# A change to a kernel

A Trainium2 kernel in raw Bass. Each change is traced through the code before it is run; then its result is given, and at the end why.

## The inputs

From the reference program:

~~~python
D_MODEL = 1024
BATCH = 1
SEQ = 1024
DEPTH = 1
GRID_W = 64
CTX_LEN = 256
HY_WIDTH = 512
HY_ORDER = 2
HY_COLS = (HY_ORDER + 1) * HY_WIDTH
S5_WIDTH = 512
S5_GROUP = 16
S5_GROUPS = S5_WIDTH // S5_GROUP
S5_STATE = 64
MIX_WIDTH = HY_WIDTH + S5_WIDTH
IN_COLS = HY_COLS + S5_WIDTH
SHORT_CONV = 3
POS_EMB_DIM = 33
FILTER_WIDTH = 64
FILTER_OUT = HY_ORDER * 2 * HY_WIDTH
DECAY_FAST = 0.3
DECAY_SLOW = 1.5
DECAY_TARGET = 1e-2
N_EXPERTS = 16
EXPERT_FF = 2816
CAPACITY_FACTOR = 2
N_MOD = 6
NORM_EPS = 1e-6
kernel_name = "hybrid_hyena_s5_ec_dit_block"
~~~

The reference program's inputs, by name, type and shape:

~~~text
x: float32 [1, 1024, 1024]
c: float32 [1, 1024]
ctx: float32 [1, 256, 1024]
c_ctx: float32 [1024]
mod_w: float32 [1, 1024, 6144]
mod_b: float32 [1, 6144]
norm1_g: float32 [1, 1024]
norm2_g: float32 [1, 1024]
w_in: float32 [1, 1024, 2048]
w_out: float32 [1, 1024, 1024]
conv_w: float32 [1, 3, 1536]
conv_b: float32 [1, 1536]
hy_w1: float32 [1, 33, 64]
hy_b1: float32 [1, 64]
hy_freq: float32 [1, 2, 64]
hy_w2: float32 [1, 64, 64]
hy_b2: float32 [1, 64]
hy_w3: float32 [1, 64, 2048]
hy_b3: float32 [1, 2048]
hy_bias: float32 [1, 2, 512]
s5_lam_re: float32 [1, 2, 32, 64]
s5_lam_im: float32 [1, 2, 32, 64]
s5_log_step: float32 [1, 2, 32]
s5_b_re: float32 [1, 2, 32, 64, 16]
s5_b_im: float32 [1, 2, 32, 64, 16]
s5_c_re: float32 [1, 2, 32, 16, 64]
s5_c_im: float32 [1, 2, 32, 16, 64]
s5_d: float32 [1, 512]
s5_glu_w: float32 [1, 512, 512]
s5_glu_b: float32 [1, 512]
router_w: float32 [1, 1024, 16]
ex_w_gate: float32 [1, 16, 1024, 2816]
ex_w_up: float32 [1, 16, 1024, 2816]
ex_w_down: float32 [1, 16, 2816, 1024]
final_g: float32 [1024]
~~~

## The kernel

This version passes the check below. Parts that the changes do not touch are left out, as marked.

~~~python
import math
from contextlib import ExitStack
import concourse.bass as bass
import numpy as np
from concourse import mybir
F32 = mybir.dt.float32
F32R = mybir.dt.float32r
I32 = mybir.dt.int32
U32 = mybir.dt.uint32
ALU = mybir.AluOpType
ACT = mybir.ActivationFunctionType
AX = mybir.AxisListType
P = 128
D = 1024
SEQ = 1024
CTX = 256
TOK = CTX + SEQ
KD = D // P
GRID = 64
HY = 512
HQ = HY // P
S5W = 512
NG, NP, NH = 32, 64, 16
PAIRS = NG // 2
T = 8
CH = TOK // T
CCH = CTX // T
XCH = SEQ // T
EPS = 1e-6
NE, FF, CAP = 16, 2816, 128
HALF = SEQ // 2
FEATS, FW = 33, 64
ROUND = 12582912.0
TURN = 6.2831845
INV_TURN = 1.0 / (2.0 * math.pi)
NEXP = 2 * (T + 1)
LAGS = (2 * T - 1) * NH
ROWS = {"c": (0, 8), "c_ctx": (8, 8), "norm1": (16, 8), "conv": (24, 36), "conv_b": (60, 12),
        "d": (72, 4), "glu_b": (76, 4), "mod_b": (80, 16)}
NROWS = 96
def shape_constants():
    low = np.arange(HALF // 2, dtype=np.float64)
    f = np.concatenate([low, HALF - 1 - low])
    tp = np.concatenate([np.arange(0, HALF, 2), np.arange(1, HALF, 2)]).astype(np.float64)
    out = {}
    def tiles(m):
        return m.reshape(4, P, -1).transpose(1, 0, 2)
    def blocks(mats):
        a = np.stack([tiles(m) for m in mats], 1)
        return np.ascontiguousarray(a.reshape(P, 4, 4, 4, P).transpose(3, 0, 1, 2, 4)).astype(np.float32)
    def ang(shift):
        return [2 * np.pi * np.outer(2 * tp + par + shift, f + 0.5) / (2 * SEQ) for par in range(2)]
    quarter = [2 * np.pi * np.outer(4 * low + r, low + 0.5) / (2 * SEQ) for r in range(4)]
    cos, sin = ([fn(a) for a in quarter] for fn in (np.cos, np.sin))
    mats = np.stack([sin[0], sin[2], sin[1], sin[3], cos[1], -cos[3], cos[0], cos[2], cos[1], cos[3], sin[1], -sin[3]])
    mats = mats.reshape(2, 6, 2, P, 2, P).transpose(4, 0, 3, 1, 2, 5)
    out["dft_filter"] = np.ascontiguousarray(mats.reshape(4, P, 6, 2, P)).astype(np.float32)
# ... lines 58 to 64 stand in the diff
    omega = 2.0 * np.pi * t / SEQ
    fr = np.linspace(1e-4, bands - 1, bands)
    out["feats_t"] = np.concatenate([tt[None], np.cos(np.outer(fr, omega)), -np.sin(np.outer(fr, omega))]).astype(np.float32)
    deltas = np.abs(np.linspace(math.log(1e-2) / 0.3, math.log(1e-2) / 1.5, HY))
    out["decay"] = np.ascontiguousarray(np.exp(-np.outer(tt, deltas)).reshape(8, P, HY).transpose(1, 0, 2)).astype(np.float32)
    steps = np.concatenate([np.arange(T + 1), np.arange(T, -1, -1), np.arange(CH)])
    out["steps"] = np.tile(steps.astype(np.float32), (P, 1))
    out["identity"] = np.eye(P, dtype=np.float32)
    return out
class Links:
    def __init__(self, eng, sem):
        self.eng, self.sem, self.n = eng, sem, 0
    def __call__(self, ins):
        self.n += 1
        ins.then_inc(self.sem, 1)
        self.eng.wait_ge(self.sem, self.n)
def bcast(ap, shape):
    return ap.unsqueeze(len(shape) - 1).to_broadcast(shape)
class Core:
    def __init__(self, nc, ctx, ins, consts, out):
        self.nc, self.ctx, self.i, self.c, self.out = nc, ctx, ins, consts, out
        self.base = -(-nc.sbuf_base // 32) * 32
        self.arena = ctx.enter_context(nc.sbuf_tensor("arena", [P, 206 * 256], F32))
        self.ps = ctx.enter_context(nc.psum_tensor("psum", [P, 8, 512], F32))
        a = self.arena
        kb = 256
        def at(first, n, start=0):
            return a[:, int((start + first) * kb):int((start + first) * kb) + int(n * kb)]
        self.at = at
        self.greg = at(0, 32)
        self.x2t = at(32, 16).rearrange("p (q t) -> p q t", q=HQ)
        self.v = at(176, 16).rearrange("p (j c) -> p j c", j=8)
        self.x1 = at(0, 16).rearrange("p (j c) -> p j c", j=8)
        self.spec = at(88, 32).rearrange("p (a f c) -> p a f c", a=4, f=4)
        self.ring = at(120, 32).rearrange("p (s n) -> p s n", s=4)
        self.tmp = at(152, 24)
        self.bc = at(176, 20).rearrange("p (b n) -> p b n", b=5)
        small = at(196, 8)
        self.cols = small[:, 0:NROWS]
        self.mod_cols = small[:, 96:128].rearrange("p (j w) -> p j w", w=2)
        self.ident = small[:, 128:256]
        self.ones = small[:, 256:384]
        self.rstd = small[:, 384:400]
        self.inv_col = small[:, 400:404]
        self.scale1 = small[:, 404:420].rearrange("p (w k) -> p w k", w=2)
        self.gate_t = small[:, 420:436]
        self.idx_t = small[:, 436:452].bitcast(I32)
        self.idx_now = small[:, 452:453].bitcast(U32)
        self.inv_row = small[:, 512:1024]
        self.small = small
        self.extra = small[:, 1024:2048]
        s5p = at(204, 2)
        self.steps = s5p[:, 0:NEXP + CH]
        self.tau8, self.r8 = s5p[:, 192:224], s5p[:, 224:256]
        dram = lambda name, *shape: nc.dram_tensor(name, shape, F32).ap()
        self.s5_in, self.s5_out = dram("scratch_s5_in", 4, P, 2048), dram("scratch_s5_out", 4, P, 2048)
        self.s5_local = dram("scratch_s5_local", PAIRS, 32, LAGS)
        self.G1, self.A2, self.SH2, self.G2, self.FG = range(5)
        self.spec_d = dram("scratch_spec", 2, 4, P, 2048)
        self.mod_d = dram("scratch_mod", 4, D)
        self.x1_d, self.x2_d = dram("scratch_x1", P, 8, HY), dram("scratch_x2", P, HQ, SEQ)
        self.z_u = nc.dram_tensor("scratch_u", (S5W, T, CH), F32).ap()
        self.z_y = nc.dram_tensor("scratch_y", (S5W, T, XCH), F32).ap()
        self.h2 = nc.dram_tensor("scratch_h2", (SEQ, D), F32).ap()
        self.moe = nc.dram_tensor("scratch_moe", (SEQ, D), F32).ap()
        self.stage_sems = []
    def over(self, name, first, n, dtype=F32R):
        return self.nc.alloc_sbuf_tensor_at(name, [P, n * 256], dtype, offset=self.base + first * 1024)[:, :]
    def sem(self, name):
        self.stage_sems.append(self.nc.alloc_semaphore(name=name))
        return self.stage_sems[-1]
    def end_stage(self):
        if self.stage_sems:
            self.nc.clear_and_free_semaphores(self.stage_sems)
            self.nc.all_engine_barrier()
        self.stage_sems = []
def prepare(k):
    nc, ps = k.nc, k.ps
    NC = 2 * PAIRS
    QA = 4
    NU, NSLOT = 24, 3
    tt, ts, stt = nc.vector.tensor_tensor, nc.vector.tensor_scalar, nc.vector.scalar_tensor_tensor
    sd = k.greg.rearrange("p (w j c) -> p w j c", w=2, j=8)
    ring = k.at(32, 16).rearrange("p (s n) -> p s n", s=2)
# ... lines 149 to 153 left out
    half = k.at(64, 4).rearrange("p (w c) -> p w c", w=2)
# ... lines 155 to 181 left out
    par = k.extra
    lt = par[:, 0:96]
    dt, xr, tau = par[:, 96:128], par[:, 128:160], par[:, 160:192]
    m2, q0, q1, w0, w1s = (par[:, 192 + 32 * i:224 + 32 * i] for i in range(5))
    cneg = par[:, 512:1024].rearrange("p (c h) -> p c h", c=NC)
    wmod = k.i["mod_w"].rearrange("l (k p) n -> p (l k) n", p=P)
    loaded, ready, turned, silu, colsd, hload, hmm, hready, sine, sload, rload, spread, sturned, bturned, brawd, ctd, bbd = (
        k.sem("a_" + n) for n in ("rows", "const", "turned", "silu", "cols", "hload", "hmm", "hready", "sine", "sload", "rload", "spread",
                                  "sturned", "bturned", "braw", "ct", "bbar"))
    used, ev, tr, rowput, kload, kmm, kf, absd, summed, asum, accd, amm, afree, sdr, own, pown, hybin = (
        k.sem("a_" + n) for n in ("used", "ev", "tr", "rowput", "kload", "kmm", "kf", "abs", "summed", "asum", "acc", "amm", "afree", "sd", "own", "pown", "hyb"))
    aready, adone, cn, otd, epd, bdd, str_, lmm, sev, put_in, put_out, put_lw = (
        k.sem("s_" + n) for n in ("aready", "adone", "cneg", "ot", "ep", "bd", "tr", "lmm", "ev", "put_in", "put_out", "put_lw"))
    dmm, cp, done = (k.sem("d_" + n) for n in ("mm", "cp", "done"))
    wgot = [k.sem(f"a_w{s}") for s in range(NSLOT)]
    biasin = [k.sem(f"a_bias{s}") for s in range(2)]
    dgot = [k.sem(f"d_got{s}") for s in range(2)]
    sput = [k.sem(f"d_put{s}") for s in range(2)]
    row_banks = (6, 0)
    def table(eng, link, out, q, d, cre, cim, first, sign, s0, s1):
        cols = slice(d * PAIRS + QA * q, d * PAIRS + QA * q + QA)
        e = slice(first[d], first[d] + T)
# ... lines 204 to 216 left out
    with nc.Block() as block:
        @block.sync
        def _(sp):
# ... lines 220 to 222 left out
            def unit(u):
                c4, kk = divmod(u, 8)
# ... lines 225 to 235 left out
            def row_out(c4):
                sp.wait_ge(ev, c4 + 1)
                for g in range(4):
                    r, h = divmod(4 * (c4 - 1) + g, 2)
                    sp.dma_start(k.mod_d[r:r + 1, h * 512:h * 512 + 512], mod_rows[32 * g:32 * g + 1, c4 % 2, :]).then_inc(rowput, 16)
            def dft(h):
                if h >= 2:
                    sp.wait_ge(dmm, 3 * (h - 2) + 3)
                sp.dma_start(ring[:, h % 2, 0:1536], k.c["dft_filter"][h % 4].rearrange("p m k n -> p (m k n)")).then_inc(dgot[h % 2], 16)
            def spec_out(i):
                order, g = divmod(i, 2)
                sp.wait_ge(done, 6 * i + 6)
# ... lines 248 to 341 left out
        def _(pe):
            def unit(u):
                c4, kk = divmod(u, 8)
# ... lines 345 to 374 left out
            def step(i):
                h, s = i // 3, i % 6
                pe.wait_ge(dgot[h % 2], 16 * (h // 2 + 1))
                if i >= 3:
                    pe.wait_ge(done, i - 2)
                m = ring[:, h % 2, 0:1536].rearrange("p (m k n) -> p m k n", m=6, k=2)
# ... lines 381 to 388 left out
            def quarter(q):
                pe.wait_ge(afree, q // 2 + 1)
                pe.wait_ge(epd, q + 1)
                for i in range(4):
                    r, d = divmod(i, 2)
# ... lines 394 to 470 left out
            pe.wait_ge(done, 12)
# ... lines 472 to 492 left out
        def _(act):
# ... lines 494 to 513 left out
            def half_of(i):
                act.wait_ge(dmm, i + 1)
                if i >= 6:
                    act.wait_ge(done, i - 5)
                nc.scalar.activation(half[:, (i // 3) % 2, :], ps[:, 1, :], ACT.Copy).then_inc(cp, 1)
            def quarter(q):
                for i in range(4):
                    r, d = divmod(i, 2)
# ... lines 522 to 570 left out
        def _(dve):
            link = Links(dve, own)
# ... lines 573 to 607 left out
            def even(i):
                h = i // 3
                dve.wait_ge(cp, h + 1)
                if h % 2:
                    dve.wait_ge(summed, 8 * (i // 12) + 7)
                tt(even_p[h % 2], ps[:, 0, :], half[:, h % 2, :], ALU.add)
                tt(even_m[h % 2], ps[:, 0, :], half[:, h % 2, :], ALU.subtract).then_inc(done, 1)
                dve.wait_ge(done, i + 1)
            def odd(i):
# ... lines 617 to 621 left out
                if s == 1:
                    tt(o[:, 1, :], b, even_p[0], ALU.add)
                    tt(o[:, 3, :], b, even_p[0], ALU.subtract).then_inc(done, 1)
                elif s == 2:
                    tt(o[:, 1, :], b, even_m[0], ALU.subtract)
                    tt(o[:, 3, :], b, even_m[0], ALU.add).then_inc(done, 1)
                elif s == 4:
                    tt(o[:, 0, :], even_p[1], b, ALU.add)
                    tt(o[:, 2, :], even_p[1], b, ALU.subtract).then_inc(done, 1)
                else:
                    tt(o[:, 0, :], even_m[1], b, ALU.add)
                    tt(o[:, 2, :], even_m[1], b, ALU.subtract).then_inc(done, 1)
                dve.wait_ge(done, i + 1)
# ... lines 635 to 640 left out
            def diagonals(q):
# ... lines 642 to 645 left out
                for w in range(2):
                    p = slice(NP * w, NP * w + NP)
# ... lines 648 to 780 left out
def mix(k):
    nc, ps = k.nc, k.ps
# ... lines 783 to 811 left out
    array = lambda first: k.at(first, 2.5).rearrange("p (c j) -> p c j", j=CH)
    cs = [(array(first), array(first + 2.5)) for first in (0, 5, 10, 170)]
    t3, t4 = array(15), array(17.5)
    t12 = [(array(first), array(first + 2.5)) for first in (20, 122)]
    bu = [(array(first), array(first + 2.5)) for first in (160, 25)]
    turn_t, dec = array(30), array(32.5)
    uc = [k.at(first, 2.5).rearrange("p (g j) -> p g j", j=CH) for first in (156, 192, 165)]
# ... lines 819 to 822 left out
    got = [k.sem(f"p_x{s}") for s in range(NX)]
    wgot = [k.sem(f"p_w{s}") for s in range(NW)]
    uout = [k.sem(f"p_uout{s}") for s in range(3)]
    x1o, x2o = ([k.sem(f"p_{n}out{q}") for q in range(HQ)] for n in ("x1", "x2"))
    ss, mean, root, inv, norm, tr, ev, hhi, hlo = (k.sem("p_" + n) for n in ("ss", "mean", "root", "inv", "norm", "tr", "ev", "hhi", "hlo"))
    mm, mid, conv, own, whi, wlo, vtr, vev, pre = (k.sem("p_" + n) for n in ("mm", "mid", "conv", "own", "whi", "wlo", "vtr", "vev", "pre"))
    tgot, ogot = k.sem("q_in"), k.sem("q_out")
    ugot = [k.sem(f"q_u{b}") for b in range(3)]
    yput = [k.sem(f"q_put{b}") for b in range(2)]
    smm, sev, angs, angc, sins, omm, oev, scand, std = (k.sem("q_" + n) for n in ("smm", "sev", "angs", "angc", "sins", "omm", "oev", "scan", "std"))
    w_in = k.i["w_in"].rearrange("l (k p) n -> p (l k) n", p=P)
    spans = [slice(0, 512), slice(512, 1024), slice(0, CTX)]
    def columns_of(n):
        return slice(n * P - CTX, n * P - CTX + P) if n >= 2 else slice(n * P, n * P + P)
# ... lines 837 to 840 left out
    with nc.Block() as block:
        @block.sync
        def _(sp):
# ... lines 844 to 848 left out
            def weights(n):
                if n >= NW:
                    sp.wait_ge(mm, last_unit[n - NW] + 1)
# ... lines 852 to 867 left out
            def out_tables(q):
                if q:
                    sp.wait_ge(omm, q)
                else:
                    sp.wait_ge(mm, last_unit[2] + 2)
# ... lines 873 to 929 left out
            sp.dma_start(k.ring[:, 0, :], k.c["dft_signal"][0].rearrange("p m k n -> p (m k n)")).then_inc(pre, 16)
# ... lines 931 to 937 left out
        def _(pe):
# ... lines 939 to 945 left out
            def product(i):
# ... lines 947 to 958 left out
                last.then_inc(mm, 1)
# ... lines 960 to 968 left out
            def states(q):
# ... lines 970 to 975 left out
                for c in range(C):
                    d, a = divmod(c, A)
# ... lines 978 to 991 left out
            def outputs(q):
# ... lines 993 to 996 left out
                for w in range(2):
                    for a in range(A):
                        p = slice(NP * w, NP * w + NP)
# ... lines 1000 to 1026 left out
        def _(act):
# ... lines 1028 to 1036 left out
            def scaled(n):
                act.wait_ge(inv, n // 2 + 1)
# ... lines 1039 to 1045 left out
            def high_part(n):
                act.wait_ge(wgot[n % NW], 16 * (n // NW + 1))
                if n >= NW:
                    act.wait_ge(mm, last_unit[n - NW] + 1)
                nc.scalar.activation(whigh[n % NW], wraw[n % NW], ACT.Copy).then_inc(whi, 1)
            def middle(i):
                n, s = units[i]
                c = chunks[n]
                act.wait_ge(mm, i + 1)
# ... lines 1055 to 1059 left out
                elif 11 <= n < 15:
                    act.wait_ge(x2o[n - 11], 16)
                elif n == 15:
# ... lines 1063 to 1072 left out
            def sines(q):
                cos, sin = cs[q % 4]
# ... lines 1075 to 1153 left out
        def _(dve):
            link = Links(dve, own)
# ... lines 1156 to 1159 left out
            def inverses(ch):
                dve.wait_ge(root, ch + 1)
                nc.vector.reciprocal(rstd(ch), rstd(ch)).then_inc(inv, 1)
# ... lines 1163 to 1184 left out
            def inputs(i):
                n, s = units[i]
                dve.wait_ge(mm, i + 1)
# ... lines 1188 to 1193 left out
            def keep(m):
                q, r = divmod(m, 2)
# ... lines 1196 to 1210 left out
            def angles(q):
                cos, sin = cs[q % 4]
                if q == 3:
                    dve.wait_ge(uout[2], 16)
                for d in range(2):
                    cols = slice(d * PAIRS + A * q, d * PAIRS + A * q + A)
# ... lines 1217 to 1224 left out
            def factors(q):
                for d in range(2):
                    cols = slice(d * PAIRS + A * q, d * PAIRS + A * q + A)
                    link(nc.vector.tensor_copy(dec[:, A * d:A * d + A, :], bcast(k.r8[:, cols], [P, A, CH])))
                link(nc.vector.memset(dec[:, :, 0:1], 0.0))
            def turn_in(q):
                cos, sin = cs[q % 4]
                (bre, bim), (t1, t2) = bu[q % 2], t12[q % 2]
                dve.wait_ge(sins, 2 * q + 2)
                dve.wait_ge(sev, C * (q + 1))
                if q >= 2:
                    dve.wait_ge(omm, q - 1)
                if q == 1:
                    dve.wait_ge(mm, last_unit[2] + 2)
                tt(t1, bre, cos, ALU.mult)
                tt(t3, bim, sin, ALU.mult)
                tt(t2, bim, cos, ALU.mult)
                link(tt(t4, bre, sin, ALU.mult))
                tt(t1, t1, t3, ALU.add)
                link(tt(t2, t2, t4, ALU.subtract))
            def scans(q):
                (bre, bim), (t1, t2) = bu[q % 2], t12[q % 2]
                nc.vector.tensor_tensor_scan(flat(bre), flat(dec), flat(t1), 0.0, ALU.mult, ALU.add)
                nc.vector.tensor_tensor_scan(flat(bim), flat(dec), flat(t2), 0.0, ALU.mult, ALU.add).then_inc(scand, 1)
                dve.wait_ge(scand, q + 1)
            def turn_back(q):
                cos, sin = cs[q % 4]
                (bre, bim), (t1, t2) = bu[q % 2], t12[q % 2]
                tt(t1, bre, cos, ALU.mult)
                tt(t3, bim, sin, ALU.mult)
                tt(t2, bre, sin, ALU.mult)
                link(tt(t4, bim, cos, ALU.mult))
                tt(t1, t1, t3, ALU.subtract)
                tt(t2, t2, t4, ALU.add).then_inc(std, 1)
            means(0)
            inverses(0)
            evacuate(0)
            means(1)
            inverses(1)
            evacuate(1)
            evacuate(2)
            low_part(0)
            evacuate(3)
            means(2)
            inverses(2)
            evacuate(4)
            low_part(1)
            unit(0)
            evacuate(5)
            means(3)
            inverses(3)
            low_part(2)
            unit(1)
            evacuate(6)
            evacuate(7)
            means(4)
            inverses(4)
            unit(2)
            evacuate(8)
            evacuate(9)
            angles(0)
            for i in range(3, 8):
                unit(i)
            angles(1)
            unit(8)
            factors(0)
            angles(2)
            unit(9)
            for q in range(NQ):
                i = 8 + 3 * q
                if q == 0:
                    unit(i + 2)
                    turn_in(q)
                    scans(q)
                    turn_back(q)
                else:
                    turn_in(q)
                    unit(i + 1)
                    scans(q)
                    turn_back(q)
                    unit(i + 2)
                if q + 3 < NQ:
                    angles(q + 3)
                if q + 1 < NQ:
                    factors(q + 1)
                unit(i + 3)
            for i in range(33, len(units)):
# ... lines 1312 to 1318 stand in the diff
    u = k.at(160, 16).rearrange("p (w c) -> p w c", w=8)
    ul = k.at(16, 16).rearrange("p (q n) -> p q n", q=4)
# ... lines 1321 to 1327 stand in the diff
    with nc.Block() as block:
        @block.sync
        def _(sp):
# ... lines 1331 to 1337 stand in the diff
            for f in range(1, 4):
                signal(f)
                spectra(0, f)
            sp.dma_start(k.x1, k.x1_d).then_inc(xgot, 16)
            sp.dma_start(k.x2t, k.x2_d).then_inc(xgot, 16)
            for i in range(4):
                sp.wait_ge(mm, i + 1)
                inverse(i)
                if i:
                    sp.wait_ge(done, i)
                    spectra(1, i - 1)
            sp.wait_ge(done, 4)
            spectra(1, 3)
            for par in range(2):
                sp.wait_ge(inv, 4 * par + 4)
                signal(2 * par)
                signal(2 * par + 1)
            sp.wait_ge(fin, 8)
            sp.dma_start(k.yl, k.z_y.rearrange("(q p) t j -> p q (t j)", p=P)).then_inc(ygot, 16)
            for q in range(4):
                sp.dma_start(ul[:, q, :].rearrange("p (t j) -> p t j", t=T), k.z_u[q * P:(q + 1) * P, :, CCH:CH]).then_inc(ygot, 16)
            for i in range(4):
                sp.wait_ge(mm, i + 5)
                inverse(i)
            for n, row in enumerate((k.G1, k.SH2, k.A2, k.G2)):
                sp.dma_start(k.bc[:, row, :], k.mod_d[n:n + 1, :].to_broadcast([P, D])).then_inc(rgot, 16)
            sp.dma_start(k.bc[:, k.FG, :], k.i["final_g"].rearrange("(a n) -> a n", a=1).to_broadcast([P, D])).then_inc(rgot, 16)
            sp.wait_ge(done, 8)
            sp.dma_start(k.wo, k.i["w_out"].rearrange("l (q p) n -> p (l q) n", p=P)).then_inc(wgot, 16)
            sp.dma_start(k.gw, k.i["s5_glu_w"].rearrange("l (q p) n -> p (l q) n", p=P)).then_inc(ggot, 16)
            sp.dma_start(norm2, k.i["norm2_g"].to_broadcast([P, D])).then_inc(rgot, 16)
            sp.wait_ge(ggot, 16)
        @block.tensor
        def _(pe):
            def forward(order, f, mats):
                m = k.ring[:, f, :].rearrange("p (m k n) -> p m k n", m=4, k=4)
                for mat in mats:
# ... lines 1375 to 1396 stand in the diff
                for f in range(4):
# ... lines 1398 to 1404 stand in the diff
                        pe.wait_ge(fin, 8)
# ... lines 1406 to 1428 stand in the diff
                for f in range(4):
                    i = 4 * order + f
                    act.wait_ge(mm, i + 1)
                    if i >= 2:
                        act.wait_ge(done, i - 1)
                    b = bank(order, f)
                    nc.scalar.activation(half[:, f % 2, 0, :], ps[:, b + 1, :], ACT.Copy)
                    nc.scalar.activation(half[:, f % 2, 1, :], ps[:, b + 3, :], ACT.Copy).then_inc(cp, 1)
            for q in range(4):
                act.wait_ge(pre, q + 1)
                nc.scalar.activation(k.yl[:, q, :], k.yl[:, q, :], ACT.Gelu_apprx_tanh).then_inc(gel, 1)
            act.wait_ge(wgot, 16)
            act.wait_ge(inv, 12)
            for kk in (3, 0, 1):
                nc.scalar.activation(k.w_high[kk], k.wo[:, kk, :], ACT.Copy).then_inc(whi, 1)
            for q in range(4):
                act.wait_ge(fin, 13 + q)
                nc.scalar.activation(k.x_high[q], k.x2t[:, q, :], ACT.Copy).then_inc(xhi, 1)
        @block.vector
        def _(dve):
            link = Links(dve, own)
            tt = nc.vector.tensor_tensor
            def combine(order, f):
                i = 4 * order + f
                dve.wait_ge(cp, i + 1)
                dve.wait_ge(sgot[f], 16 * order + 16)
                b = bank(order, f)
                co, so = half[:, f % 2, 0, :], half[:, f % 2, 1, :]
                re, um, reb, umb = (u[:, i, :] for i in range(4))
# ... lines 1458 to 1464 stand in the diff
                    tt(t0, a, kre, ALU.mult)
                    tt(t1, m, kim, ALU.mult)
                    tt(t2, m, kre, ALU.mult)
                    link(tt(t3, a, kim, ALU.mult))
                    tt(a, t0, t1, ALU.add)
# ... lines 1470 to 1481 stand in the diff
                tt(t0, re, um, ALU.add)
                tt(t1, umb, reb, ALU.add)
                tt(t2, re, um, ALU.subtract)
                link(tt(t3, umb, reb, ALU.subtract))
                tt(re, t0, t1, ALU.add)
                tt(um, t2, t3, ALU.add)
                tt(reb, t3, t2, ALU.subtract)
                link(tt(umb, t0, t1, ALU.subtract))
                for a, m in enumerate((re, um, reb, umb)):
                    last = nc.vector.scalar_tensor_tensor(gp[:, a, :], m, root, gm[:, a, :], ALU.mult, ALU.add)
                link(last)
                for a, m in enumerate((re, um, reb, umb)):
                    last = nc.vector.scalar_tensor_tensor(gm[:, a, :], m, -root, gm[:, a, :], ALU.mult, ALU.add)
                last.then_inc(done, 1)
                dve.wait_ge(done, i + 1)
            def gated(n):
                par, tile = divmod(n, 4)
                dve.wait_ge(inv, 9 + n)
                o = k.x2t[:, tile, :].rearrange("p (q e r) -> p r e q", e=2, r=2)[:, par]
                nc.vector.scalar_tensor_tensor(o, ps[:, bank(1, 0) + n % 4, :].rearrange("p (e q) -> p e q", e=2), k.inv_col[:, tile:tile + 1], o, ALU.mult, ALU.mult).then_inc(fin, 1)
            def low_weights(i, kk):
                dve.wait_ge(whi, i + 1)
                tt(k.w_low[kk], k.wo[:, kk, :], k.w_high[kk].bitcast(F32), ALU.subtract).then_inc(wlo, 1)
            def low_rows(q):
                dve.wait_ge(xhi, q + 1)
                tt(k.x_low[q], k.x2t[:, q, :], k.x_high[q].bitcast(F32), ALU.subtract).then_inc(xlo, 1)
            for f in range(4):
                combine(0, f)
            dve.wait_ge(xgot, 32)
            for n in range(8):
                dve.wait_ge(inv, n + 1)
                tt(k.v[:, n, :], ps[:, n % 4, :], k.x1[:, n, :], ALU.mult).then_inc(fin, 1)
            for f in range(4):
                combine(1, f)
            dve.wait_ge(ygot, 80)
            r = ROWS["d"][0]
            for q in range(4):
                nc.vector.scalar_tensor_tensor(k.yl[:, q, :], ul[:, q, :], k.cols[:, r + q:r + q + 1], k.yl[:, q, :], ALU.mult, ALU.add).then_inc(pre, 1)
            for n in range(4):
                gated(n)
            dve.wait_ge(rgot, 96)
            nc.vector.scalar_tensor_tensor(k.bc[:, k.A2, :], k.bc[:, k.A2, :], 1.0, norm2, ALU.add, ALU.mult)
            for i, kk in enumerate((3, 0, 1)):
                low_weights(i, kk)
            gated(4)
            gated(5)
            low_rows(0)
            gated(6)
            low_rows(1)
            gated(7)
            low_rows(2)
            low_rows(3)
def output_and_route(k):
    nc, ps = k.nc, k.ps
    NR = 2 * NE
    yl, gw, wo = k.yl, k.gw, k.wo
    y5 = k.at(56, 16).rearrange("p (q n) -> p q n", q=4)
    sg = k.at(72, 8).rearrange("p (s n) -> p s n", s=4)
    x2 = k.x2v
    x_high, x_low, w_high, w_low = k.x_high, k.x_low, k.w_high, k.w_low
    y_high, y_low = ([k.over(f"g_y{n}{q}", at + 4 * q, 4) for q in range(4)] for n, at in (("high", 16), ("low", 56)))
    h2 = k.at(48, 8).rearrange("p (s n) -> p s n", s=2)
    h2t = k.extra
    free = k.small[:, 512:1024]
    rw = free[:, 0:128].rearrange("p (k e) -> p k e", k=KD)
    lg = free[:, 128:256].rearrange("p (m e) -> p m e", m=8)
    red, sums = free[:, 256:288], free[:, 288:304].rearrange("p (m h) -> p m h", h=2)
    upper = free[:, 304:304 + 4 * NE].rearrange("p (n e) -> p n e", n=4)
    aff = k.at(124, 2)[0:NR, :]
    vals, vrev = (k.at(128 + i, 1)[0:NR, 0:CAP] for i in range(2))
    idx = k.at(130, 1)[0:NR, 0:CAP].bitcast(U32)
    idf, irev = (k.at(131 + i, 1)[0:NR, 0:CAP] for i in range(2))
    column = lambda m: (m % 4) * NR + (m // 4) * NE
    yhi, ylo, whi, wlo = (k.sem("g_" + n) for n in ("yhi", "ylo", "whi", "wlo"))
    mm, sig, fin, got, omm, own, xg = (k.sem("g_" + n) for n in ("mm", "sig", "fin", "got", "omm", "own", "x"))
    rgot, ss, mean, rt, hh, tr, tev, lmm, ex, exd, atr, ftr, spilled, sel_in = (
        k.sem("r_" + n) for n in ("load", "ss", "mean", "sqrt", "h2", "tr", "tev", "lmm", "ex", "exp", "atr", "ftr", "spilled", "sel"))
    put = [k.sem(f"r_put{s}") for s in range(2)]
    with nc.Block() as block:
        @block.sync
        def _(sp):
# ... lines 1563 to 1565 left out
            sp.wait_ge(mm, 8)
# ... lines 1567 to 1581 left out
        def _(act):
            nc.scalar.activation(w_high[2], wo[:, 2, :], ACT.Copy).then_inc(whi, 1)
            r = ROWS["glu_b"][0]
            for n in range(8):
                q, h = divmod(n, 2)
                act.wait_ge(mm, n + 1)
                if n >= 4:
                    act.wait_ge(fin, n - 3)
                nc.scalar.activation(sg[:, n % 4, :], ps[:, n % 4, :], ACT.Sigmoid, bias=k.cols[:, r + q:r + q + 1]).then_inc(sig, 1)
            for q in range(4):
                act.wait_ge(fin, 2 * q + 2)
                nc.scalar.activation(y_high[q], y5[:, q, :], ACT.Copy).then_inc(yhi, 1)
                nc.scalar.activation(w_high[4 + q], wo[:, 4 + q, :], ACT.Copy).then_inc(whi, 1)
            def squares(n):
                m, h = divmod(n, 2)
# ... lines 1597 to 1625 left out
        def _(pe):
            def products(n, tiles):
                m, h = divmod(n, 2)
                t, f = slice(m * P, (m + 1) * P), slice(h * 512, (h + 1) * 512)
                for kk in tiles:
# ... lines 1631 to 1650 left out
            for n in range(8):
                q, h = divmod(n, 2)
# ... lines 1653 to 1656 left out
                last.then_inc(mm, 1)
# ... lines 1658 to 1683 left out
        def _(dve):
            link = Links(dve, own)
            for n in range(8):
                q, h = divmod(n, 2)
# ... lines 1688 to 1690 left out
                nc.vector.tensor_tensor(o, sg[:, n % 4, :].rearrange("p (t j) -> p t j", t=4), a, ALU.mult).then_inc(fin, 1)
# ... lines 1692 to 1695 left out
            def residual(n):
                m, h = divmod(n, 2)
# ... lines 1698 to 1701 left out
                else:
                    dve.wait_ge(fin, 8)
# ... lines 1704 to 1710 left out
            def normed(m):
# ... lines 1712 to 1717 left out
                else:
                    dve.wait_ge(mm, 8)
# ... lines 1720 to 1738 left out
            for i in range(CAP // 8):
                s = slice(8 * i, 8 * i + 8)
# ... lines 1741 to 1750 left out
            nc.vector.tensor_scalar(ib, both[:, 3, 1], float(HALF), None, ALU.add)
            link(nc.vector.tensor_copy(ia, both[:, 2, 0]))
            first = upper[:, 3]
            link(nc.vector.tensor_tensor(first, va, both[:, 1, 1], ALU.is_ge))
            nc.vector.tensor_tensor(k.gate_t, va, both[:, 1, 1], ALU.max)
            link(nc.vector.tensor_tensor(ia, ia, ib, ALU.subtract))
            link(nc.vector.tensor_tensor(ia, ia, first, ALU.mult))
            link(nc.vector.tensor_tensor(ia, ia, ib, ALU.add))
            link(nc.vector.tensor_copy(k.idx_t, ia))
class Weights:
    chunks = [(0, 1024), (1024, 1024), (2048, FF - 2048)]
    NCW = len(chunks)
    FT = FF // P
    KH = KD // 2
    NS, NHI = 6, 3
    DOWN = 4 * NCW
    tiles = [min(4, FF // P - 4 * d) for d in range(-(-FF // 512))]
    UNITS = DOWN + len(tiles)
    def __init__(self, k):
        assert self.UNITS % self.NS == 0 and self.UNITS % self.NHI == 0
        self.raw = [k.over(f"w_raw{s}", 16 * s, 16, F32) for s in range(self.NS)]
        self.got = [k.ctx.enter_context(k.nc.semaphore(f"e_got{s}")) for s in range(self.NS)]
        self.gate_up = [k.i[n].rearrange("l e (k p) f -> l e p k f", p=P) for n in ("ex_w_gate", "ex_w_up")]
        self.down = [k.i["ex_w_down"][:, :, 512 * d:512 * d + P * t, :].rearrange("l e (p f) n -> l e p f n", p=P) for d, t in enumerate(self.tiles)]
    def elements(self, n):
        return self.KH * self.chunks[n // 4][1] if n < self.DOWN else self.tiles[n - self.DOWN] * D
    def load(self, eng, e, n):
# ... lines 1778 to 1783 left out
        else:
            d = n - self.DOWN
            src = self.down[d][0, bass.ds(e, 1)].rearrange("e p f n -> p (e f) n")
            dst = self.raw[s][:, 0:w].rearrange("p (f n) -> p f n", f=self.tiles[d])
        eng.dma_start(dst, src).then_inc(self.got[s], 16)
def experts(k):
    nc, ps = k.nc, k.ps
    wt = k.weights
    chunks, KH, NCW, FT, NS, NHI, UNITS, DOWN, tiles = wt.chunks, wt.KH, wt.NCW, wt.FT, wt.NS, wt.NHI, wt.UNITS, wt.DOWN, wt.tiles
# ... lines 1793 to 1802 left out
    at_cols = lambda c: slice(chunks[c][0], chunks[c][0] + chunks[c][1])
# ... lines 1804 to 1807 left out
    used, hi_done, lo_done, idxr, gat, xtr, xev, silu, amul, atr, ahi, alo, yev, put, spared = (
        k.sem("e_" + n) for n in ("used", "high", "low", "idx", "gather", "xtr", "xev", "silu", "amul", "atr", "ahi", "alo", "yev", "put", "spared"))
    xhi = k.sem("e_xhi")
# ... lines 1811 to 1818 left out
    with nc.Block() as block:
        @block.sync
        def _(sp):
            def loads(e, first):
                for n in range(first, UNITS):
# ... lines 1824 to 1856 left out
        def _(pe):
# ... lines 1858 to 1862 left out
            def transpose_act(e, c):
# ... lines 1864 to 1866 left out
                for d in (2 * c, 2 * c + 1):
                    t = tiles[d]
# ... lines 1869 to 1872 left out
            def products(e, last_e):
                pe.wait_ge(xev, e + 1)
                for n in range(UNITS):
                    pe.wait_ge(lo_done, e * UNITS + n + 1)
                    h, l = high[n % NHI], low[n % NS]
                    if n < DOWN:
# ... lines 1879 to 1881 left out
                        for kl in range(KH):
                            kk = KH * (n % 2) + kl
                            x = slice(kk * P, (kk + 1) * P)
                            for b in range(2):
                                n0, n1 = 512 * b, min(512 * (b + 1), w)
                                f = slice(kl * w + n0, kl * w + n1)
# ... lines 1888 to 1891 left out
                    else:
# ... lines 1893 to 1896 left out
                        for i in range(tiles[d]):
                            f = 4 * d + i
                            a = slice(f * P, (f + 1) * P)
                            for x, m, first in ((at_h, h, True), (at_h, l, False), (at_l, h, False)):
                                for half in range(2):
                                    last = nc.tensor.matmul(ps[:, 6 + half, :], x[:, a], m[:, i * D + half * 512:i * D + (half + 1) * 512],
                                                            start=f == 0 and first, stop=f == FT - 1 and x is at_l)
# ... lines 1904 to 1913 left out
        def _(act):
# ... lines 1915 to 1922 left out
            def step(e, last_e):
                for n in range(UNITS):
                    if n + 2 < UNITS:
                        high_part(e, n + 2)
                    elif not last_e:
# ... lines 1928 to 1945 left out
        def _(dve):
# ... lines 1947 to 1953 left out
            def step(e, last_e):
                for n in range(UNITS):
                    if n + 1 < UNITS:
                        low_part(e, n + 1)
                    elif not last_e:
# ... lines 1959 to 1979 left out
def finish(k):
# ... lines 1981 to 1984 left out
    ss, mean, rt, put, own = (k.sem("z_" + n) for n in ("ss", "mean", "sqrt", "put", "own"))
    outd, got = k.sem("z_out"), [k.sem(f"z_load{m}") for m in range(8)]
    with nc.Block() as block:
# ... lines 1988 to 2005 left out
        def _(dve):
            link = Links(dve, own)
# ... lines 2008 to 2034 left out
def kernel(**inputs):
# ... lines 2036 to 2041 left out
    for name in _INS:
        a = _np.ascontiguousarray(inputs[name])
# ... lines 2044 to 2048 left out
    out = nc.dram_tensor("out", (1, SEQ, D), _mybir.dt.float32, kind="ExternalOutput").ap()
# ... lines 2050 to 2052 left out
~~~

## The check

Each version is built for the chip and then run in the instruction-level simulator with its race detector on. The run must end, and the outputs must be finite and agree with the reference within bounds. A version can fail by a data race, a semaphore race, a deadlock, NaN or inf, wrong values, a read of memory that it has not written, or a refusal by the build. The simulator fills memory that was never written with NaN and refuses most reads of bytes that still belong to an earlier tile. The race detector takes semaphore waits and drains, with what follows from them, as order. Queue order serves between TensorE's matmuls and transposes, except in the row-tile case below; on another engine it does not order a compute instruction's write after an earlier compute instruction's read, whatever the distance. It also counts as data races, when nothing orders them, two engines on one PSUM bank and 32-partition quadrant, reads included; two matmuls from different row tiles of one tiling mode into one bank and quadrant; and two Pool instructions in which different Q7 cores both read or both write the same 16 partitions, the cores being counted from each operand's start partition. A wait on an engine's compute instruction covers its earlier compute instructions. Most reads of SBUF or PSUM bytes last written under another tensor's name are refused, padding included.

## Change 1, to the kernel above

~~~diff
--- before.py
+++ after.py
@@ -58,7 +58,7 @@
     even, odd = ang(0.5)
     out["dft_signal"] = blocks([np.cos(even), np.cos(odd), np.sin(even), np.sin(odd)])
     inv = [fn(a).T / SEQ for a in (even, odd) for fn in (np.cos, np.sin)]
-    out["dft_inverse"] = np.ascontiguousarray(np.stack([m[:HALF // 2].reshape(2, P, HALF).transpose(1, 0, 2) for m in inv])).astype(np.float32)
+    out["dft_inverse"] = np.ascontiguousarray(np.stack([tiles(m)[:, (0, 1, 3), :] for m in inv])).astype(np.float32)
     t = np.concatenate([np.arange(r, SEQ, 4) for r in range(4)])
     tt = np.linspace(0.0, 1.0, SEQ, dtype=np.float32)[t].astype(np.float64)
     bands = (FEATS - 1) // 2
@@ -1312,7 +1312,7 @@
                 unit(i)
 def long_convs(k):
     nc, ps = k.nc, k.ps
-    g = k.at(48, 32).rearrange("p (e a f c) -> p e a f c", e=2, a=4, f=2)
+    g = k.at(48, 32).rearrange("p (w e a c) -> p w e a c", w=2, e=2, a=4)
     tile_of = (0, 2, 1, 3)
     root = math.sqrt(0.5)
     half = k.at(152, 8).rearrange("p (b w c) -> p b w c", b=2, w=2)
@@ -1321,7 +1321,7 @@
     norm2 = k.at(168, 4)
     ring = [k.sem(f"l_ring{s}") for s in range(4)]
     sgot = [k.sem(f"l_spec{f}") for f in range(4)]
-    mm, cp, own, done, inv, fin = (k.sem("l_" + n) for n in ("mm", "cp", "own", "done", "inv", "fin"))
+    mm, cp, read, own, done, inv, fin = (k.sem("l_" + n) for n in ("mm", "cp", "read", "own", "done", "inv", "fin"))
     xgot, rgot, ygot, wgot, ggot, pre, gel, whi, wlo, xhi, xlo = (k.sem("l_" + n) for n in ("x", "rows", "y", "w", "gw", "pre", "gelu", "whi", "wlo", "xhi", "xlo"))
     def bank(order, f):
         return 4 * ((f + order) % 2)
@@ -1331,7 +1331,7 @@
             def signal(f):
                 sp.dma_start(k.ring[:, f, :], k.c["dft_signal"][tile_of[f]].rearrange("p m k n -> p (m k n)")).then_inc(ring[f], 16)
             def inverse(i):
-                sp.dma_start(k.ring[:, i, 0:1024], k.c["dft_inverse"][i].rearrange("p k n -> p (k n)")).then_inc(ring[i], 16)
+                sp.dma_start(k.ring[:, i, 0:1536], k.c["dft_inverse"][i].rearrange("p k n -> p (k n)")).then_inc(ring[i], 16)
             def spectra(order, f):
                 sp.dma_start(k.spec[:, :, f, :], k.spec_d[order, tile_of[f]].rearrange("p (a c) -> p a c", a=4)).then_inc(sgot[f], 16)
             spectra(0, 0)
@@ -1375,22 +1375,25 @@
                     for kk in range(4):
                         last = nc.tensor.matmul(ps[:, bank(order, f) + mat, :], m[:, mat, kk, :], k.v[:, 4 * (mat % 2) + kk, :], start=kk == 0, stop=kk == 3)
                 return last
-            def backward(order, n, pairs, halves=(0, 1)):
+            def backward(order, n, kks):
                 par, tile = divmod(n, 4)
                 o = ps[:, bank(order, 0) + n % 4, :]
-                for e in halves:
-                    if order == 0 and e != tile // 2:
-                        continue
+                e, h = divmod(tile, 2)
+                first = order
+                for kk in kks:
                     for cs in range(2):
-                        m = k.ring[:, 2 * par + cs, 0:1024].rearrange("p (k n) -> p k n", k=2)
-                        for pair in pairs:
-                            a, b = m[:, pair, 256 * e:256 * e + 256], g[:, e, 2 * par + cs, pair, :]
-                            start, stop = cs + pair == 0, cs + pair == 2
-                            if order == 0:
-                                h = tile % 2
-                                last = nc.tensor.matmul(o, a[:, h * P:(h + 1) * P], b, start=start, stop=stop)
-                            else:
-                                last = nc.tensor.matmul(o[:, 256 * e:256 * e + 256], b[:, tile * P:(tile + 1) * P], a, start=start, stop=stop)
+                        m = k.ring[:, 2 * par + cs, 0:1536].rearrange("p (k n) -> p k n", k=3)[:, kk]
+                        a = 2 * par + cs
+                        start, stop = kk == first and cs == 0, kk + cs == 3
+                        if order == 0:
+                            b = g[:, 0, e, a, :] if kk == 0 else g[:, 1, kk - 1, a, :]
+                            last = nc.tensor.matmul(o, m[:, tile * P:(tile + 1) * P], b, start=start, stop=stop)
+                        elif kk == 0:
+                            for half in range(2):
+                                t = slice(256 * half, 256 * half + 256)
+                                last = nc.tensor.matmul(o[:, t], g[:, 0, half, a, tile * P:(tile + 1) * P], m[:, t], start=False, stop=False)
+                        else:
+                            last = nc.tensor.matmul(o, g[:, 1, kk - 1, a, tile * P:(tile + 1) * P], m, start=start, stop=stop)
                 return last
             for order in range(2):
                 loads = 16 * (2 * order)
@@ -1398,7 +1401,7 @@
                     if order or f:
                         pe.wait_ge(ring[f], loads + 16 if f or not order else 32)
                     if f >= 2:
-                        pe.wait_ge(done, 4 * order + f - 1)
+                        pe.wait_ge(read, 4 * order + f - 1)
                     if order == 1 and f == 0:
                         pe.wait_ge(fin, 4)
                         forward(order, f, (0, 2))
@@ -1406,23 +1409,22 @@
                         forward(order, f, (1, 3)).then_inc(mm, 1)
                     else:
                         forward(order, f, (0, 1, 2, 3)).then_inc(mm, 1)
-                pe.wait_ge(done, 4 * order + 3)
                 pe.wait_ge(ring[0], loads + 16)
                 pe.wait_ge(ring[1], loads + 32)
+                pe.wait_ge(done, 4 * order + 2 + order)
                 for n in range(4):
-                    backward(order, n, (0,), (n // 2,) if order == 0 else (0,))
+                    backward(order, n, (order,))
+                pe.wait_ge(done, 4 * order + 3)
+                for n in range(4):
+                    backward(order, n, (1 - order,))
                 pe.wait_ge(done, 4 * order + 4)
                 for n in range(4):
-                    if order == 0:
-                        backward(order, n, (1,)).then_inc(inv, 1)
-                    else:
-                        backward(order, n, (1,), (0,))
-                        backward(order, n, (0, 1), (1,)).then_inc(inv, 1)
+                    backward(order, n, (2,)).then_inc(inv, 1)
                 pe.wait_ge(ring[2], loads + 32)
                 pe.wait_ge(ring[3], loads + 32)
                 for n in range(4, 8):
                     pe.wait_ge(fin, 8 * order + n - 3)
-                    backward(order, n, (0, 1)).then_inc(inv, 1)
+                    backward(order, n, (order, 1 - order, 2)).then_inc(inv, 1)
         @block.scalar
         def _(act):
             for order in range(2):
@@ -1458,7 +1460,8 @@
                 tt(re, ps[:, b, :], co, ALU.add)
                 tt(umb, ps[:, b, :], co, ALU.subtract)
                 tt(um, ps[:, b + 2, :], so, ALU.add)
-                link(tt(reb, ps[:, b + 2, :], so, ALU.subtract))
+                tt(reb, ps[:, b + 2, :], so, ALU.subtract).then_inc(read, 1)
+                dve.wait_ge(read, i + 1)
                 for bar, (a, m) in enumerate(((re, um), (reb, umb))):
                     kre, kim = k.spec[:, 2 * bar, f, :], k.spec[:, 2 * bar + 1, f, :]
                     t0, t1, t2, t3 = (u[:, 4 + i, :] for i in range(4))
@@ -1470,12 +1473,13 @@
                     link(tt(m, t2, t3, ALU.subtract))
                 if order == 1 and f == 0:
                     dve.wait_ge(inv, 8)
-                gp, gm = g[:, 0, :, f // 2, :], g[:, 1, :, f // 2, :]
-                if f % 2 == 0:
-                    tt(gm[:, 0, :], re, umb, ALU.add)
-                    tt(gm[:, 1, :], um, reb, ALU.add)
-                    tt(gm[:, 2, :], re, umb, ALU.subtract)
-                    tt(gm[:, 3, :], um, reb, ALU.subtract).then_inc(done, 1)
+                gp, gm = g[:, 0, 0], g[:, 0, 1]
+                if f != 1:
+                    to = gm if f == 0 else g[:, 1, f - 2]
+                    tt(to[:, 0, :], re, umb, ALU.add)
+                    tt(to[:, 1, :], um, reb, ALU.add)
+                    tt(to[:, 2, :], re, umb, ALU.subtract)
+                    tt(to[:, 3, :], um, reb, ALU.subtract).then_inc(done, 1)
                     dve.wait_ge(done, i + 1)
                     return
                 t0, t1, t2, t3 = (u[:, 4 + i, :] for i in range(4))
~~~

### Trace

1. Diff in order.
   - `dft_inverse`: frequency tiles (0,1,3) of each matrix instead of 0 and 1, so [P,3,512] per matrix.
   - `g`: same 32 KiB at 48, new axes (w e a c).
   - New semaphore `read`.
   - `inverse(i)`: DMA of 1536 columns into ring slot i.
   - `backward`: rewritten over `kks`; it writes banks `bank(order,0)+n%4` and reads `g` and the ring.
   - Forward loop: for f>=2 it waits on `read` instead of `done`.
   - Inverse phase: the waits and the kks order change.
   - `combine`: the fourth PSUM read increments `read`; only f==1 keeps the butterfly, while f=2 and f=3 go to `g[:,1,f-2]`.

2. Constant shape. `tiles(m)` on [512,512] gives [P,4,512]; indexing with (0,1,3) gives [P,3,512], or 1536 values. A ring slot is 32*256/4 = 2048 words, so 1536 fits. The view `"p (k n)"` with k=3 has n=512. The shapes agree.

3. Do the tiles match the folding? The frequencies are `concatenate([low, HALF-1-low])`. With `tile_of = (0,2,1,3)`, f=0,1 are tiles 0 and 2 (a mirrored pair), while f=2,3 are tiles 1 and 3.
   - kk=0 is folded tile 0, kk=1 is tile 1 with `g[:,1,0]`, and kk=2 is tile 3 with `g[:,1,1]`.
   - Write A=re+umb and B=um+reb at the mirrored frequency. For par 0 and even tp the angle is π/4−a, so cos·A+sin·B = root[(A+B)cos a + (A−B)sin a]. That is what `gp` holds for f=1, so the direct form is A with cos and B with sin, as `to[:,0]` and `to[:,1]` now store.
   - For par 1 the angle is 3π/4−a, giving (D−C) and (C+D) times root with C=re−umb and D=um−reb. This agrees with `reb` and `umb` after the butterfly.

   The arithmetic is right.

4. Size and first writes of `g`: 2*2*4*512 = 8192 words = 32 KiB. f=0 writes `g[:,0,1]`, f=1 writes `g[:,0,0]` and updates `g[:,0,1]`, f=2 writes `g[:,1,0]`, f=3 writes `g[:,1,1]`. kk=0 therefore needs done 2, kk=1 done 3 and kk=2 done 4. In order 0 the PE waits for 2, 3 and 4; in order 1 it waits for `4+2+1` = 7, then 7, then 8. As data dependencies through SBUF these are sufficient.

5. Accumulation flags.
   - Order 0: `first` = 0, so kk=0, cs=0 starts the full 512-column bank and `kk + cs == 3` stops at kk=2, cs=1.
   - Order 1: `first` = 1, so the full-width kk=1 product starts. The 256-column products of kk=0 use `start=False` afterwards and add, since the start matmul set the written bits of every column.
   - For n in 4..7 the tuple `(order, 1 - order, 2)` keeps that sequence.

   Only one group is open per bank.

6. Forward f>=2: does `read` release the right banks? `bank(0,f)=4*(f%2)`, so f=0 uses banks 0-3, f=1 uses 4-7, f=2 uses 0-3 and f=3 uses 4-7. f=2 waits for `read` >= 1 and f=3 for `read` >= 2. The incrementing instruction is the last PSUM read of `combine`, which sits behind `dve.wait_ge(cp, i + 1)`, so the ScalarE reads of banks b+1 and b+3 are covered too. In order 1, f=2 needs 5 and f=3 needs 6, and the formula gives both.

7. Inverse phase, order 0: what releases banks 0-3? `backward(0, n, (0,))` writes `ps[:, bank(0,0) + n % 4, :]`, which is banks 0,1,2,3. Their previous contents are forward f=2, read by ScalarE in `ps[:, b + 1, :]` and `ps[:, b + 3, :]` and by VectorE in `combine(0,2)`, with b=0. Those reads end when `read` reaches 3. The last PE waits before n=0 are:
   - `pe.wait_ge(read, 4 * order + f - 1)` at f=3, value 2, which covers only f=0 and f=1.
   - `pe.wait_ge(ring[0], 16)` and `pe.wait_ge(ring[1], 32)`. `inverse(0)` follows mm >= 1 and `inverse(1)` follows mm >= 2; the sync engine's first `done` wait, value 1, comes after `inverse(1)` is issued.
   - `pe.wait_ge(done, 4 * order + 2 + order)`, value 2, so `combine(0,1)` is over.

   The old code had `done` >= 3 here, which did cover `combine(0,2)`.

8. Could another chain imply it? done=2 comes at the end of `combine(0,1)`, and VectorE only then enters `combine(0,2)`. ScalarE for f=2 needs mm >= 3 and `done` >= 1, and its `cp` = 3 is waited on by VectorE, never by the PE at this point. The `done` >= 3 wait comes after the four first backward products. Nothing on the PE side covers `cp` 3 or `read` 3.

9. Timing picture: forward f=3 needs `read` 2 and puts 16 matmuls into banks 4-7, while VectorE still has `combine(0,1)` to finish. When done becomes 2, VectorE starts the reads of banks 0 and 2 for f=2 as the PE becomes free to start bank 0. The first backward matmul (start=True) overwrites bank 0, which `tt(re, ps[:, b, :], co, ALU.add)` and the `umb` line read. The Trainium skill's PSUM page states that a TensorE write against a VectorE or ScalarE access of the same bank and quadrant at once is a `PSUM_COLLISION`, which the hardware does not arbitrate. This is both an unordered write after read and a bank conflict.

10. Inverse phase, order 1: `bank(1,0)` = 4, so the backward products write banks 4-7, last used by forward f=2 of order 1. The wait is `done` >= 7, after `combine(1,2)`. That place is ordered; only order 0 has the gap.

11. Remaining places. Order 1, f=0 goes into banks 4-7, after done 4 covered `combine(0,3)`. Order 1, f=1 goes into banks 0-3 behind `fin` 8. Rewriting `g` in order 1 follows `dve.wait_ge(inv, 8)`, and each `inv` increment sits on the last kk=2 product. `signal(0)` and `signal(1)` wait for `inv` 4, after n=0..3 used slots 0 and 1; n=4..7 use slots 2 and 3, replaced after `inv` 8. `read` has VectorE as its only incrementer, so its waits are unambiguous. Every increment has a matching wait value, so no cycle appears.

12. Weighing: the arithmetic, flags, shapes and `g` dependencies hold. The missing order is between the f=2 reads of PSUM banks 0-3 and the first order-0 backward matmuls, gated only by `done` 2 and `read` 2 where `read` 3 (or `done` 3) marks the end of the reads. The gap is in the printed lines and exists on every schedule as a lack of order. Overwritten partial spectra could also give wrong values, but the detector should meet the race first. The forecast is a data race in `long_convs`, order 0, on banks 0-3.

Verdict before the run: it fails with a data race (chance of passing: 4 in 100).

### Result

The version failed with a data race.

~~~text
PsumBankConflict: PSUM bank conflict (core 0): PE WRITE(psum) and the earlier Activation READ(psum) both use PSUM bank 1, partitions 0-31, and nothing orders them: the earlier instruction is Activation instruction #246 and engine PE is only synchronized with Activation instructions through #245.
Prior Instruction I-5031 : ACT Activation wait:S[l_done]>=1 out=[dt.float32@arena_set+38912:[[52736, 128], [1, 512]]] in=[dt.float32@psum_set+512:[[4096, 128], [1, 512]], 0, 1, 0] func=ActivationFunctionType.Copy 
Current Instruction I-4820 :  PE Matmult out=[dt.float32@psum_set+512:[[4096, 128], [1, 512]]] in=[dt.float32@arena_set+12288:[[52736, 128], [1, 512]], dt.float32@arena_set+30848:[[52736, 128], [1, 128]]] start_tensor_calc=True stop_tensor_calc=False tile_size=(128, 128) tile_position=(0, 0) 
~~~

## Trying a fix

Step 7 found this fault. PE instruction I-4820 is an order-0 `backward` matmul into PSUM bank 1; ACT instruction I-5031 (#246) is the f=2 copy of `ps[:, b + 1, :]`, while PE has seen Activation only through #245. The repair needs `read` >= 3 first.

~~~diff
--- before.py
+++ after.py
@@ -1413,4 +1413,5 @@
                 pe.wait_ge(ring[1], loads + 32)
                 pe.wait_ge(done, 4 * order + 2 + order)
+                pe.wait_ge(read, 4 * order + 3)
                 for n in range(4):
                     backward(order, n, (order,))
~~~

`read` 3 follows the VectorE reads of banks 0-3 and, through `cp` 3, both ScalarE copies, so every first backward write is ordered. It needs only forward f=2, already issued, so no cycle arises; order 1 already holds `done` 7. The remaining risk is unprinted: the places of `k.w_high` and `k.w_low` may rest on the old layout of `g` or on the unused tails of ring slots 2 and 3. Chance of passing: 83 in 100.

The patched version passed the check.

The pass confirms that `read` 3 closes the reported conflict and that no second fault shows in the simulator; the patched version was not run on a chip. Of banks 0-3, VectorE reads only 0 and 2 in `combine(0,2)`, and ScalarE reads 1 and 3. The patch cures the fault: in order 0 the kk=0 products can still start before `done` 3, and in order 1 the wait adds nothing to `done` 7. The forecast's doubt about `k.w_high` and `k.w_low` guessed at lines left out, and no conflict there was reported.

## Why change 1 failed

A matmul that reuses a PSUM bank and 32-partition quadrant must be ordered after every engine's last read there, whatever its SBUF inputs require. The old `done` >= 3 gave both. The Trainium skill's PSUM page states that a TensorE write and a ScalarE read on one bank and quadrant at once raise `PSUM_COLLISION` and can return wrong data. A chip is therefore exposed whenever the two overlap, and an early overwrite would also lose the spectrum; not run.

The trace in hindsight. The forecast before the run was right. Steps 7 and 8 decided it, and they hold. Step 9 illustrated the gap with VectorE on bank 0, while the message names ScalarE; step 8 had already covered that engine.

Step 11 is false in "Every increment has a matching wait value": the printed `long_convs` code increments `gel`, `wlo` and `xlo` and never waits on them. No cycle follows from that.

The patched version passes with the new shapes, `g` layout and accumulation order unchanged, which supports steps 2 to 5 in the simulator. It also agrees with step 10, since order 1 gains no new order from the added wait.

To carry over. When a wait on finished results is lowered or moved so that matmuls start earlier, check separately that their input is written and that every engine's last read of the output PSUM banks is covered by a wait.
